# A change to a kernel

A Trainium2 kernel in Tile. Each change is traced through the code before it is run; then its result is given, and at the end why.

## The inputs

From the reference program:

~~~python
D_MODEL = 2048
BATCH = 1
SEQ = 512
DEPTH = 1
N_MIXERS = 3
GRID_W = 64
BRANCH_W = D_MODEL
NORM_EPS = 1e-6
POOL_WINDOWS = (2, 4, 8, 16)
N_POOL_GROUPS = 4
POOL_GROUP_DIM = BRANCH_W // N_POOL_GROUPS
GLA_HEADS = 4
GLA_KEY_W = D_MODEL // 2
GLA_VAL_W = BRANCH_W
GLA_DK = GLA_KEY_W // GLA_HEADS
GLA_DV = GLA_VAL_W // GLA_HEADS
GLA_LOWRANK = 16
GLA_TAU = 16.0
GLA_CHUNK = 64
ATTN_HEAD_DIM = 128
ATTN_HEADS = BRANCH_W // ATTN_HEAD_DIM
ATTN_KV_HEADS = 4
ATTN_GROUP = ATTN_HEADS // ATTN_KV_HEADS
ATTN_Q_W = ATTN_HEADS * ATTN_HEAD_DIM
ATTN_KV_W = ATTN_KV_HEADS * ATTN_HEAD_DIM
ATTN_BLOCK = 128
ROPE_AXIS_DIM = ATTN_HEAD_DIM // 2
ROPE_THETA = 10000.0
HEAD_DIM = 64
A_Q_HEADS = 12
A_KV_HEADS = 4
A_GROUP = A_Q_HEADS // A_KV_HEADS
WINDOW = 128
BLOCK = 128
B_HEADS = 12
C_HEADS = 4
C_HEAD_DIM = 128
MEM_TOKENS = 256
N_BRANCHES = 3
A_WIDTH = A_Q_HEADS * HEAD_DIM
A_KV_WIDTH = A_KV_HEADS * HEAD_DIM
B_WIDTH = B_HEADS * HEAD_DIM
C_WIDTH = C_HEADS * C_HEAD_DIM
def setup_inputs(seed=0):
    out = dict(first_inputs(seed))
    for name, value in second_inputs(seed + 1).items():
        if name != "x":
            out[name + "_2"] = value
    return out
def setup_inputs(seed=0):
    import zlib
    import numpy as np
    out = dict(_drawn_inputs(seed))
    spreads = {}
    factors = {'b_mod': 4.053,
     'pool_scale': 2.941,
     'norm_gain_2': 8.0,
     'mem_norm_gain_2': 8.0,
     'q_gain_a_2': 8.0,
     'k_gain_a_2': 8.0,
     'sinks_a_2': 200.0,
     'q_gain_b_2': 8.0,
     'k_gain_b_2': 8.0,
     'q_gain_c_2': 8.0,
     'k_gain_c_2': 8.0}
    for name, (base, spread) in spreads.items():
        noise = np.random.default_rng([zlib.crc32(name.encode()), seed]).standard_normal(out[name].shape)
        drawn = base * np.exp(spread * noise) if base else spread * noise
        out[name] = __import__('jax').numpy.asarray(drawn.astype(out[name].dtype))
    for name, factor in factors.items():
        out[name] = (out[name] * factor).astype(out[name].dtype)
    return out
~~~

## The kernel

This version passes the check below. Parts that the changes do not touch are left out, as marked.

~~~python
import numpy as np
from contextlib import ExitStack
import concourse.bass as bass
import concourse.tile as tile
from concourse import mybir
F32 = mybir.dt.float32
F32R = mybir.dt.float32r
AF = mybir.ActivationFunctionType
ALU = mybir.AluOpType
AX = mybir.AxisListType
PSUM = bass.MemoryType.PSUM
P = 128
D = 2048
T = 512
NT = T // P
NK = D // P
MEM = 256
EPS = 1e-6
NEG = -1e30
POOL_WINDOWS = (2, 4, 8, 16)
SLOPES = [float(v) for v in np.exp2(np.float32(-8.0) * np.arange(1, 13, dtype=np.float32) / np.float32(12))]
R_BMOD, R_C, R_PS, R_NG, R_MG, R_QA, R_KA, R_QB, R_KB, R_QC, R_KC = 0, 48, 64, 80, 96, 112, 113, 114, 115, 116, 117
NROWS = 118
QA, KA, VA, ZA, QB, KB, VB, ZB, FB, GL = 0, 768, 1024, 1280, 2048, 2816, 3584, 4352, 5120, 6156
class Stream:
    def __init__(self, nc, plan, raw, hl, bufs, ahead):
        self.nc, self.plan, self.hlp = nc, plan, hl
        self.raw, self.bufs, self.out = raw, bufs, 0
        self.ahead = ahead
        self.nd = self.ns = 0
        self.raws, self.ready, self.queue = {}, [], []
        self.gemv = None
    def _dma(self):
        pool, w, row0, kc, n, segs, key = self.plan[self.nd]
        raw = self.raw.tile([P, 1024], F32, tag="raw", name="raw")
        v = raw[:, : kc * n].rearrange("p (j n) -> p j n", n=n)
        for c0, m, d0 in segs:
            src = w[row0 : row0 + kc * P, c0 : c0 + m].rearrange("(j p) n -> p j n", p=P)
            self.nc.sync.dma_start(v[:, :, d0 : d0 + m], src)
        self.raws[self.nd] = v
        self.out += 1
        self.nd += 1
    def pump(self):
        while self.nd < len(self.plan) and self.out < self.bufs:
            self._dma()
    def _piece(self):
        if not self.queue:
            self.pump()
            if self.ns >= self.nd:
                return False
            pool, w, row0, kc, n, segs, key = self.plan[self.ns]
            v = self.raws.pop(self.ns)
            self.ns += 1
            if key is None:
                h = kc // 2
                self.queue = [(pool, v[:, :h, :], None, False), (pool, v[:, h:, :], None, True)]
            else:
                self.queue = [(pool, v, key, True)]
        pool, v, key, last = self.queue.pop(0)
        if key is None:
            kc, n = v.shape[1], v.shape[2]
            hi = self.hlp.tile([P, 512], F32R, tag="whi", name="whi")
            lo = self.hlp.tile([P, 512], F32R, tag="wlo", name="wlo")
            h3 = hi[:, : kc * n].rearrange("p (j n) -> p j n", n=n)
            l3 = lo[:, : kc * n].rearrange("p (j n) -> p j n", n=n)
            self.nc.scalar.copy(h3, v)
            self.nc.vector.tensor_tensor(out=l3, in0=v, in1=h3.bitcast(F32), op=ALU.subtract)
            self.ready.append((h3, l3))
        else:
            self.gemv(key, v)
        if last:
            self.out -= 1
            self.pump()
        return True
    def whole(self):
        self.pump()
        self.ns += 1
        return self.raws.pop(self.ns - 1)
    def done(self):
        self.out -= 1
        self.pump()
    def fill(self, n):
        while len(self.ready) < n and self._piece():
            pass
    def take(self, n=1):
        self.fill(n + self.ahead)
        r, self.ready = self.ready[:n], self.ready[n:]
        return r
def build(tc, nc, x, vecs, bgate, fg, sinks, bforget, w_mod, w_pin, w_grp, w_pout, mem, w_in, w_kv,
          w_ba, w_bb, w_bc, w_out, ident, tri, dmask, rel, csel, edge, out):
    es = ExitStack()
    with es:
        _build(es, tc, nc, x, vecs, bgate, fg, sinks, bforget, w_mod, w_pin, w_grp, w_pout, mem, w_in, w_kv,
               w_ba, w_bb, w_bc, w_out, ident, tri, dmask, rel, csel, edge, out)
def _build(es, tc, nc, x, vecs, bgate, fg, sinks, bforget, w_mod, w_pin, w_grp, w_pout, mem, w_in, w_kv,
           w_ba, w_bb, w_bc, w_out, ident, tri, dmask, rel, csel, edge, out):
    V, S, PE = nc.vector, nc.scalar, nc.tensor
    mult, add, sub, vmax, vmin = ALU.mult, ALU.add, ALU.subtract, ALU.max, ALU.min
    def r32(ap):
        return ap.bitcast(F32)
    plan = []
    def ent(w, kp, segs, n=512, kc=2, pool="S", key=None, row0=None):
        plan.append((pool, w, kp * kc * P if row0 is None else row0, kc, n, segs, key))
    for kp in range(8):
        for c in range(2):
            ent(w_kv, kp, [(512 * c, 512, 0)])
    for kp in range(8):
        ent(w_pin, kp, [(0, 512, 0)])
        ent(w_pin, kp, [(512, 384, 0)], n=384)
    shifts = [(k, c) for k in range(NK) for c in range(2)]
    def plan_shift(n):
        for k, c in shifts[:n]:
            ent(w_mod, 0, [(1024 * c, 1024, 0)], n=1024, kc=1, row0=k * P, key=("s", c, k))
        del shifts[:n]
    for r in range(2):
        ent(w_pin, 0, [(896, 128, 0)], n=128, kc=8, row0=1024 * r)
        plan_shift(2)
    def plan_group(w, segs, n=512, grp=None, gate=None, shift=0):
        for kp in range(8):
            if gate is not None:
                ent(w_mod, kp, [(4096 + 512 * gate, 512, 0)], key=("g", gate, kp))
            ent(w, kp, segs, n=n)
            plan_shift(shift)
            if grp is not None and kp in (3, 6):
                plan_grp(grp, kp == 6)
    def plan_grp(g, half):
        ent(w_grp, 0, [(0, 512, 0)], row0=512 * g + 256 * half)
    for g in (2, 3):
        plan_group(w_pin, [(512 * g, 512, 0)], grp=g - 2, shift=2)
    plan_grp(2, 0)
    plan_grp(2, 1)
    for g in range(4):
        plan_group(w_pin, [(2048 + 512 * g, 512, 0)], grp=3 if g == 0 else None)
    for cg in range(4):
        plan_group(w_pout, [(512 * cg, 512, 0)], gate=cg)
    CG = [(5120, 346), (5466, 346), (5812, 344)]
    for c0, n in CG:
        plan_group(w_in, [(c0, n, 0)], n=n)
    for a in range(2):
        plan_group(w_in, [(QA + 384 * a, 384, 0), (KA + 128 * a, 128, 384)])
        plan_group(w_in, [(VA + 128 * a, 128, 0), (ZA + 384 * a, 384, 128)])
    for b in range(3):
        plan_group(w_in, [(QB + 256 * b, 256, 0), (KB + 256 * b, 256, 256)])
        plan_group(w_in, [(VB + 256 * b, 256, 0), (ZB + 256 * b, 256, 256)])
    BR = [(w_ba, 0, 3), (w_bb, 6, 3), (w_bc, 12, 2)]
    def plan_branch(cg, i):
        w, _, npair = BR[i]
        for kp in range(npair):
            ent(w, kp, [(512 * cg, 512, 0)])
    for cg in range(4):
        for i in range(3):
            plan_group(w_in, [(GL + 2048 * i + 512 * cg, 512, 0)])
        for i in range(3):
            plan_branch(cg, i)
    for cg in range(4):
        plan_group(w_out, [(512 * cg, 512, 0)])
    mod_plan = [("G", w_mod, j2 * 256, 2, 512, [(2048 + 512 * q, 512, 0)], ("h", q, j2)) for q in range(4) for j2 in range(8)]
    base = es.enter_context(tc.tile_pool(name="base", bufs=1))
    rawp = es.enter_context(tc.tile_pool(name="rawp", bufs=3))
    hlp = es.enter_context(tc.tile_pool(name="hlp", bufs=4))
    psp = es.enter_context(tc.tile_pool(name="psp", bufs=1, space=PSUM))
    drp = es.enter_context(tc.tile_pool(name="drp", bufs=1, space=bass.MemoryType.DRAM))
    xg_d = drp.tile([T, D], F32, name="xg_d")
    idf = base.tile([P, P], F32, name="idf")
    cols = base.tile([P, NROWS], F32, name="cols")
    gains = base.tile([P, 4], F32, name="gains")
    ones = base.tile([P, P], F32, name="ones")
    csil = base.tile([P, NK], F32, name="csil")
    r12 = base.tile([P, NT], F32, name="r12")
    r1 = base.tile([P, NT], F32, name="r1")
    st2 = base.tile([P, 2, 4, NT], F32, name="st2")
    def bank(tag, name=None):
        return psp.tile([P, 512], F32, tag=tag, name=name or tag)
    st = Stream(nc, plan, rawp, hlp, 3, 2)
    lanes = [[], []]
    credit = [0.0, 0.0]
    def advance(lane=0):
        side = lanes[lane]
        while side:
            try:
                next(side[0][0])
                return
            except StopIteration:
                side.pop(0)
    def step():
        for lane, side in enumerate(lanes):
            if side:
                credit[lane] += side[0][1]
                while side and credit[lane] >= 1:
                    credit[lane] -= 1
                    advance(lane)
    def drain(lane=0):
        while lanes[lane]:
            advance(lane)
    def aside(gen, rate=1.0, lane=0):
        lanes[lane].append((gen, rate))
    def mm(ps, lhsT, rhs, start=False, stop=False):
        PE.matmul(ps, lhsT=lhsT, rhs=rhs, start=start, stop=stop)
    def mm3(ps, sh, sl, mh, ml, start, stop):
        mm(ps, sh, mh, start=start)
        mm(ps, sh, ml)
        mm(ps, sl, mh, stop=stop)
    def tile_steps(banks, k0, one, first, last, evac):
        if last:
            halves = st.take(2)
            hc = halves[0][0].shape[1]
            for b, ps in enumerate(banks):
                for i, (wh, wl) in enumerate(halves):
                    for j in range(hc):
                        one(ps, b, k0 + i * hc + j, wh[:, j, :], wl[:, j, :], first and i + j == 0, i == 1 and j == hc - 1)
                        if (j % 2 or j == hc - 1) and (i == 0 or j < hc - 1):
                            step()
                if evac is not None:
                    evac(b, ps)
                step()
        else:
            for i in range(2):
                ((wh, wl),) = st.take(1)
                hc = wh.shape[1]
                for b, ps in enumerate(banks):
                    for j in range(hc):
                        one(ps, b, k0 + i * hc + j, wh[:, j, :], wl[:, j, :], first and i + j == 0, False)
                    step()
    def chan_tile(banks, k0, ah, al, first, last, evac=None):
        def one(ps, b, k, wh, wl, start, stop):
            c = slice(b * P, (b + 1) * P)
            mm3(ps, wh[:, c], wl[:, c], ah[k], al[k], start, stop)
        tile_steps(banks, k0, one, first, last, evac)
    def tok_tile(banks, k0, ah, al, first, last, n=512, evac=None):
        def one(ps, b, k, wh, wl, start, stop):
            c = slice(b * P, (b + 1) * P)
            mm3(ps[:, :n], ah[k][:, c], al[k][:, c], wh[:, :n], wl[:, :n], start, stop)
        tile_steps(banks, k0, one, first, last, evac)
    def rsqrt(pool, y, ss, inv, n):
        a = pool.tile([P, n], F32, tag="rs_a", name="rs_a", bufs=2)
        t = pool.tile([P, n], F32, tag="rs_t", name="rs_t", bufs=2)
        V.tensor_scalar(out=a, in0=ss, scalar1=inv, scalar2=EPS, op0=mult, op1=add)
        S.activation(t, a, AF.Sqrt)
        V.reciprocal(y, t)
        V.tensor_tensor(out=t, in0=y, in1=y, op=mult)
        V.tensor_tensor(out=t, in0=t, in1=a, op=mult)
        V.tensor_scalar(out=t, in0=t, scalar1=-0.5, scalar2=1.5, op0=mult, op1=add)
        V.tensor_tensor(out=y, in0=y, in1=t, op=mult)
    M4 = ["m0", "m1", "m2", "m3"]
    S4 = ["s0", "s1", "s2", "s3"]
    kvp = ExitStack()
    kvpool = kvp.enter_context(tc.tile_pool(name="kvp", bufs=1))
    mkv = kvpool.tile([P, 2, 1024], F32, name="mkv")
    yhs = ExitStack()
    yhp = yhs.enter_context(tc.tile_pool(name="yhp", bufs=1))
    xq = [yhp.tile([P, 4, T], F32, tag=f"yh{q}", name=f"xq{q}") for q in range(4)]
    xnT = [xq[k // 4][:, k % 4, :] for k in range(NK)]
    p0 = ExitStack()
    a0 = p0.enter_context(tc.tile_pool(name="a0", bufs=1))
    mod = Stream(nc, mod_plan, p0.enter_context(tc.tile_pool(name="gp", bufs=9)), None, 9, 0)
    rows = a0.tile([P, P], F32, name="rows")
    def nat(w, i, q, tag):
        t = base.tile([P, T], F32, tag=tag, name="nat")
        nc.sync.dma_start(t, w[i * P : (i + 1) * P, q * T : (q + 1) * T])
        return t
    nc.sync.dma_start(idf, ident)
    mems = [[nat(mem, i, 0, f"h_h{4 * i}")] for i in range(2)]
    nc.sync.dma_start(rows[:NROWS, :], vecs)
    st.pump()
    for q in range(1, 4):
        for i in range(2):
            mems[i].append(nat(mem, i, q, f"h_h{4 * i + q}"))
    V.memset(ones, 1.0)
    b = bank("s3")
    PE.transpose(b[:, :NROWS], rows[:NROWS, :], idf[:NROWS, :NROWS])
    V.tensor_copy(cols, b[:, :NROWS])
    nb = [0]
    def next_bank():
        nb[0] += 1
        return bank(S4[nb[0] % 3])
    memt = []
    def mem_pair(cp):
        b = next_bank()
        mh = a0.tile([P, 2, MEM], F32R, tag="memh", name="memh", bufs=4)
        ml = a0.tile([P, 2, MEM], F32R, tag="meml", name="meml", bufs=4)
        for c in range(2):
            k = 2 * cp + c
            for i in range(2):
                PE.transpose(b[:, c * MEM + i * P : c * MEM + (i + 1) * P], mems[i][k // 4][:, (k % 4) * P : (k % 4 + 1) * P], idf)
        for c in range(2):
            k = 2 * cp + c
            g = cols[:, R_MG + k : R_MG + k + 1]
            S.activation(mh[:, c, :], b[:, c * MEM : (c + 1) * MEM], AF.Copy, scale=g)
            V.scalar_tensor_tensor(out=ml[:, c, :], in0=b[:, c * MEM : (c + 1) * MEM], scalar=g, in1=r32(mh[:, c, :]), op0=mult, op1=sub)
            memt.append((mh[:, c, :], ml[:, c, :]))
    mem_pair(0)
    S.activation(csil, cols[:, R_C : R_C + NK], AF.Silu)
    bsc1 = a0.tile([P, NK], F32, name="bsc1")
    V.tensor_scalar(out=bsc1, in0=cols[:, R_BMOD + 16 : R_BMOD + 32], scalar1=1.0, scalar2=None, op0=add)
    for i, (r, d) in enumerate(((R_QA, 64), (R_QB, 64), (R_QC, 128))):
        V.tensor_scalar(out=gains[:, i : i + 1], in0=cols[:, r : r + 1], scalar1=float(np.float32(d) ** np.float32(-0.5)),
                        scalar2=None, op0=mult)
    mem_pair(1)
    ssq = a0.tile([P, 6, 4], F32, name="ssq")
    ssx = a0.tile([P, 6], F32, name="ssx")
    rx = a0.tile([P, 6], F32, name="rx")
    xts = [[] for _ in range(NT)]
    def squares(ts, i):
        for q, t in enumerate(ts):
            junk = a0.tile([P, T], F32, tag="junk", name="junk")
            S.activation(junk, t, AF.Square, accum_out=ssq[:, i, q : q + 1])
            if q % 2:
                yield
    def x_prep():
        for tt in range(NT + 1):
            if tt < NT:
                yield from squares(xts[tt], tt)
                V.tensor_reduce(out=ssx[:, tt : tt + 1], in_=ssq[:, tt, :], axis=AX.X, op=add)
                rsqrt(a0, rx[:, tt : tt + 1], ssx[:, tt : tt + 1], 1.0 / D, 1)
                yield
# ... lines 316 to 318 left out
            if tt:
                for q in range(4):
                    b = next_bank()
                    for c in range(4):
                        PE.transpose(b[:, c * P : (c + 1) * P], xts[tt - 1][q][:, c * P : (c + 1) * P], idf)
                    (V.tensor_copy if q % 2 else S.copy)(xq[q][:, :, (tt - 1) * P : tt * P], b.rearrange("p (c t) -> p c t", t=P))
                    yield
    def mem_scales():
        for i in range(2):
            yield from squares(mems[i], 4 + i)
        V.tensor_reduce(out=ssx[:, 4:6], in_=ssq[:, 4:6, :], axis=AX.X, op=add)
        rsqrt(a0, rx[:, 4:6], ssx[:, 4:6], 1.0 / D, 2)
    h_h, h_l = [], []
    colb = bank("s3", "colb")
    accs = {}
    more = {}
    def gemv(key, v):
        kind, g, j2 = key
        if kind != "h":
            more[kind](g, j2, v)
            return
        if j2 == 0:
            accs[g] = [a0.tile([P, 512], F32, tag=f"acc{e}", name="acc", bufs=2) for e in range(2)]
        for e in range(2):
# ... lines 343 to 346 left out
            else:
                V.scalar_tensor_tensor(out=acc, in0=v[:, e, :], scalar=w, in1=acc, op0=mult, op1=add)
    def col_sums(g):
        for q in range(4):
            for e in range(2):
                mm(colb[:, 4 * g + q : 4 * g + q + 1], accs[g][e][:, q * P : (q + 1) * P], ones[:, 0:1], start=e == 0, stop=e == 1)
    def make_xs(k):
        scl = a0.tile([P, 1], F32, tag="scl", name="scl", bufs=4)
        V.tensor_tensor(out=scl, in0=colb[:, k : k + 1], in1=bsc1[:, k : k + 1], op=add)
        S.activation(xnT[k], xnT[k], AF.Copy, scale=scl)
        S.copy(h_h[k], xnT[k])
    made = [0]
    def modulation():
        for q in range(5):
            for j in range(8):
# ... lines 362 to 364 left out
                k = 4 * q - 4 + j
                if q and j < 4:
                    make_xs(k)
                    yield
                if q and 1 <= j < 5:
                    V.tensor_tensor(out=h_l[k - 1], in0=xnT[k - 1], in1=r32(h_h[k - 1]), op=sub)
                    made[0] += 1
                    yield
            if q < 4:
                col_sums(q)
    st.gemv = mod.gemv = gemv
    mb = [[bank(M4[2 * c]), bank(M4[2 * c + 1])] for c in range(2)]
    def ev_mem(c):
        def ev(i, ps):
            V.tensor_scalar(out=mkv[:, i, c * 512 : (c + 1) * 512], in0=ps, scalar1=rx[:, 4 + i : 5 + i], scalar2=None, op0=mult)
        return ev
    def mem_one(ps, b, k, wh, wl, start, stop):
        c = slice(b * P, (b + 1) * P)
        mm3(ps, memt[k][0][:, c], memt[k][1][:, c], wh, wl, start, stop)
    for kp in range(8):
        if kp < 6:
            mem_pair(kp + 2)
        for c in range(2):
# ... lines 388 to 393 left out
            if i == 1:
                aside(x_prep(), 0.9)
                aside(mem_scales(), 0.5)
            if i == 7:
                aside(modulation(), 0.25, 1)
            if i == 12:
                drain()
                h_h.extend(base.tile([P, T], F32R, tag=f"h_h{k}", name=f"h_h{k}") for k in range(NK))
                h_l.extend(base.tile([P, T], F32R, tag=f"h_l{k}", name=f"h_l{k}") for k in range(NK))
            tile_steps(mb[c], 2 * kp, mem_one, kp == 0, kp == 7, ev_mem(c))
    mod.bufs = 9
    def pace(rate):
        lanes[1][0] = (lanes[1][0][0], rate)
    ub = [bank(t) for t in M4]
    u1 = [bank(t) for t in S4[:3]]
    for kp in range(8):
        while made[0] <= 2 * kp + 1:
            advance(1)
        if kp == 0:
            pace(0.7)
        chan_tile(ub, 2 * kp, h_h, h_l, kp == 0, kp == 7)
        chan_tile(u1, 2 * kp, h_h, h_l, kp == 0, kp == 7)
    drain(1)
    p0.close()
    ys = ExitStack()
    yp = ys.enter_context(tc.tile_pool(name="yp", bufs=1))
    yr = [yp.tile([P, T], F32, tag=f"yl{k}", name=f"yr{k}") for k in range(NK)]
    y_h, y_l = [None] * NK, [None] * NK
    p1 = ExitStack()
    a1 = p1.enter_context(tc.tile_pool(name="a1", bufs=1))
    ups = [a1.tile([P, 4, 528], F32, name=f"up{i}") for i in range(2)]
    edg = a1.tile([P, 4, 2, 8], F32, name="edg")
    nc.sync.dma_start(edg, edge)
    for up in ups:
        V.memset(up[:, :, 0:8], 0.0)
        V.memset(up[:, :, 520:528], 0.0)
    def evac_u(g):
        def ev(b, ps):
            S.copy(ups[g % 2][:, b, 8:520], ps)
        return ev
    def pooled(i, cp, ph, pl):
        up = ups[i % 2]
        w = POOL_WINDOWS[i]
        for c in range(2):
            ct = 2 * cp + c
            o = 8 - w // 2
            src, s0, span = up[:, ct, :], o, 1
            while span < w:
                n = T + w - 2 * span
                t = a1.tile([P, 528], F32, tag=f"tr{span % 3}", name="tr", bufs=1)
                V.tensor_tensor(out=t[:, :n], in0=src[:, s0 : s0 + n], in1=src[:, s0 + span : s0 + span + n], op=add)
                src, s0 = t, 0
                span *= 2
                if span < w:
                    yield
            hw = w // 2
            V.tensor_tensor(out=src[:, :hw], in0=src[:, :hw], in1=edg[:, i, 0, :hw], op=mult)
            if hw > 1:
                V.tensor_tensor(out=src[:, T - hw + 1 : T], in0=src[:, T - hw + 1 : T], in1=edg[:, i, 1, : hw - 1], op=mult)
            praw = a1.tile([P, T], F32, tag="praw", name="praw", bufs=2)
            V.scalar_tensor_tensor(out=praw, in0=src[:, :T], scalar=1.0 / w, in1=up[:, ct, 8:520], op0=mult, op1=sub)
            S.copy(ph[c], praw)
            V.tensor_tensor(out=pl[c], in0=praw, in1=r32(ph[c]), op=sub)
            yield
    grp_banks = {}
    def new_pool(i, cp):
        ph = [a1.tile([P, T], F32R, tag=f"ph{c}", name="ph") for c in range(2)]
        pl = [a1.tile([P, T], F32R, tag=f"pl{c}", name="pl") for c in range(2)]
        aside(pooled(i, cp, ph, pl), 0.32)
        return ph, pl
    def grp_tile(i, cp, pool):
        drain()
        if cp == 0:
            grp_banks[i] = [bank(t) for t in S4]
        chan_tile(grp_banks[i], 0, pool[0], pool[1], cp == 0, cp == 1)
    def grp_out(i):
        for ct in range(4):
            k = 4 * i + ct
            S.activation(yr[k], grp_banks[i][ct], AF.Copy, scale=cols[:, R_PS + k : R_PS + k + 1])
            yield
    def evac_g(g):
        yh = yhp.tile([P, 4, T], F32R, tag=f"yh{g}", name=f"y_h{g}")
        def ev(b, ps):
            k = 4 * g + b
            y_h[k] = yh[:, b, :]
            sg = a1.tile([P, T], F32, tag="sg", name="sg", bufs=2)
            S.activation(sg, ps, AF.Silu)
            V.tensor_tensor(out=sg, in0=yr[k], in1=sg, op=mult)
            S.copy(y_h[k], sg)
            y_l[k] = yp.tile([P, T], F32R, tag=f"yl{k}", name=f"y_l{k}")
            V.tensor_tensor(out=y_l[k], in0=sg, in1=r32(y_h[k]), op=sub)
        return ev
    def pool_loop(evac, grp=None):
        banks = [bank(t) for t in M4]
        if grp is not None:
            pool = new_pool(grp, 0)
        for kp in range(8):
            chan_tile(banks, 2 * kp, h_h, h_l, kp == 0, kp == 7, evac=evac)
            if grp is not None and kp == 3:
                grp_tile(grp, 0, pool)
                pool = new_pool(grp, 1)
            if grp is not None and kp == 6:
                grp_tile(grp, 1, pool)
                aside(grp_out(grp), 0.5)
    sacc = [a1.tile([P, 1024], F32, name=f"sacc{c}") for c in range(2)]
    def shift_part(c, k, v):
        w, v = csil[:, k : k + 1], v[:, 0, :]
        if k == 0:
            V.tensor_scalar(out=sacc[c], in0=v, scalar1=w, scalar2=None, op0=mult)
        else:
            V.scalar_tensor_tensor(out=sacc[c], in0=v, scalar=w, in1=sacc[c], op0=mult, op1=add)
    more["s"] = shift_part
    shf = a1.tile([P, NK], F32, name="shf")
    def add_shift():
        for k in range(NK + 1):
            if k < NK:
                S.activation(xnT[k], xnT[k], AF.Identity, bias=shf[:, k : k + 1])
                S.copy(h_h[k], xnT[k])
            if k:
                V.tensor_tensor(out=h_l[k - 1], in0=xnT[k - 1], in1=r32(h_h[k - 1]), op=sub)
            yield
    gacc = {}
    def gate_part(cg, kp, v):
        if kp == 0:
            gacc[cg] = yp.tile([P, 512], F32, tag="gacc", name="gacc", bufs=2)
        for j in range(2):
            k = 2 * kp + j
            if k == 0:
                V.tensor_scalar(out=gacc[cg], in0=v[:, j, :], scalar1=csil[:, k : k + 1], scalar2=None, op0=mult)
            else:
                V.scalar_tensor_tensor(out=gacc[cg], in0=v[:, j, :], scalar=csil[:, k : k + 1], in1=gacc[cg], op0=mult, op1=add)
    more["g"] = gate_part
    for b in range(4):
        evac_u(0)(b, ub[b])
    for b in range(3):
        evac_u(1)(b, u1[b])
    ub = [bank("s3")]
    for r in range(2):
        chan_tile(ub, 8 * r, h_h, h_l, r == 0, r == 1, evac=lambda b, ps: evac_u(1)(3, ps))
    for g in (2, 3):
        pool_loop(evac_u(g), grp=g - 2)
    pool = new_pool(2, 0)
    sb = bank("m0", "shb")
    for k in range(NK):
        mm(sb[:, k : k + 1], sacc[k // 8][:, (k % 8) * P : (k % 8 + 1) * P], ones[:, 0:1], start=True, stop=True)
    V.tensor_tensor(out=shf, in0=sb[:, 0:NK], in1=cols[:, R_BMOD : R_BMOD + NK], op=add)
    grp_tile(2, 0, pool)
    pool = new_pool(2, 1)
    aside(add_shift(), 1.0, 1)
    grp_tile(2, 1, pool)
    aside(grp_out(2), 0.5)
    while lanes[1]:
        advance(1)
    for g in range(4):
        pool_loop(evac_g(g), grp=3 if g == 0 else None)
    pob = [bank(t) for t in M4]
    for kp in range(6):
        tok_tile(pob, 2 * kp, y_h, y_l, kp == 0, False)
    drain()
    p1.close()
    p2 = ExitStack()
    a2 = p2.enter_context(tc.tile_pool(name="a2", bufs=1))
    fgr = a2.tile([P, D], F32, name="fgr")
    nc.sync.dma_start(fgr, fg.partition_broadcast(P))
    bgr = a2.tile([P, D], F32, name="bgr")
    nc.sync.dma_start(bgr, bgate.partition_broadcast(P))
    def new_x(cg, ts, xrs, xgs):
        for tt in range(NT + 1):
            if tt < NT:
                V.tensor_tensor(out=xrs[tt], in0=ts[tt], in1=xrs[tt], op=add)
                xgs.append(a2.tile([P, 512], F32, tag=f"xg{tt}", name="xg"))
                V.tensor_tensor(out=xgs[tt], in0=xrs[tt], in1=fgr[:, cg * 512 : (cg + 1) * 512], op=mult)
            if tt:
                S.activation(ts[tt - 1], xrs[tt - 1], AF.Square, accum_out=st2[:, 0, cg, tt - 1 : tt])
                S.activation(ts[tt - 1], xgs[tt - 1], AF.Square, accum_out=st2[:, 1, cg, tt - 1 : tt])
            yield
    def transp_hn(cg, xgs):
        yield
        yield
        for ct in range(4):
            k = 4 * cg + ct
            b = bank(S4[ct])
            for tt in range(NT):
                PE.transpose(b[:, tt * P : (tt + 1) * P], xgs[tt][:, ct * P : (ct + 1) * P], idf)
            g = cols[:, R_NG + k : R_NG + k + 1]
            S.activation(h_h[k], b, AF.Copy, scale=g)
            V.scalar_tensor_tensor(out=h_l[k], in0=b, scalar=g, in1=r32(h_h[k]), op0=mult, op1=sub)
            yield
        for tt in range(NT):
            nc.sync.dma_start(xg_d[tt * P : (tt + 1) * P, cg * 512 : (cg + 1) * 512], xgs[tt])
    def row_scales():
        ssum = a2.tile([P, 2, NT], F32, name="ssum")
        for q in range(2):
            V.tensor_tensor(out=ssum[:, q, :], in0=st2[:, q, 0, :], in1=st2[:, q, 1, :], op=add)
            for cg in (2, 3):
                V.tensor_tensor(out=ssum[:, q, :], in0=ssum[:, q, :], in1=st2[:, q, cg, :], op=add)
        rsqrt(a2, r1, ssum[:, 0, :], 1.0 / D, NT)
        V.tensor_tensor(out=ssum[:, 1, :], in0=ssum[:, 1, :], in1=r1, op=mult)
        V.tensor_tensor(out=ssum[:, 1, :], in0=ssum[:, 1, :], in1=r1, op=mult)
        rsqrt(a2, r12, ssum[:, 1, :], 1.0 / D, NT)
        V.tensor_tensor(out=r12, in0=r12, in1=r1, op=mult)
        yield
    for cg in range(4):
        banks = [bank(t) for t in M4] if cg else pob
        xrs = []
        xgs = []
        grow = a2.tile([P, 512], F32, tag="grow", name="grow", bufs=2)
        ts = []
        def ev(tt, ps, cg=cg, grow=grow, ts=ts, xrs=xrs, xgs=xgs):
            t = a2.tile([P, 512], F32, tag=f"t{tt}", name="t")
            V.tensor_tensor(out=t, in0=ps, in1=grow, op=mult)
            ts.append(t)
            if tt == NT - 1:
                aside(new_x(cg, ts, xrs, xgs), 0.3)
        for kp in range(0 if cg else 6, 8):
            if kp == 6:
                drain()
                for tt in range(NT):
                    xr = a2.tile([P, 512], F32, tag=f"xr{tt}", name="xr")
                    nc.sync.dma_start(xr, x[tt * P : (tt + 1) * P, cg * 512 : (cg + 1) * 512])
                    xrs.append(xr)
            if kp == 7:
                gp = bank("s3", "gps")
                mm(gp, ones, gacc[cg], start=True, stop=True)
                V.tensor_tensor(out=grow, in0=gp, in1=bgr[:, cg * 512 : (cg + 1) * 512], op=add)
            tok_tile(banks, 2 * kp, y_h, y_l, kp == 0, kp == 7, evac=ev)
        aside(transp_hn(cg, xgs), 0.3)
    aside(row_scales(), 0.25)
    c0, n0 = CG[0]
    cb = [bank(t) for t in M4]
    for kp in range(6):
        tok_tile(cb, 2 * kp, h_h, h_l, kp == 0, False, n=n0)
    drain()
    p2.close()
    ys.close()
    yhs.close()
    us = ExitStack()
    uraw_p = us.enter_context(tc.tile_pool(name="uraw", bufs=1))
    ur = [uraw_p.tile([P, T], F32, tag=f"ur{k}", name=f"ur{k}") for k in range(NK)]
    p3 = ExitStack()
    a3 = p3.enter_context(tc.tile_pool(name="a3", bufs=1))
    idr = a3.tile([P, P], F32R, name="idr")
    S.copy(idr, idf)
    dmf = a3.tile([P, P], F32, name="dmf")
    nc.sync.dma_start(dmf, dmask)
    dmr = a3.tile([P, P], F32R, name="dmr")
    S.copy(dmr, dmf)
    rels = a3.tile([P, 256], F32, name="rels")
    nc.sync.dma_start(rels, rel)
    csl = a3.tile([P, 12], F32, name="csl")
    nc.sync.dma_start(csl, csel)
    snk = a3.tile([P, 12], F32, name="snk")
    nc.sync.dma_start(snk, sinks.partition_broadcast(P))
    bfg = a3.tile([P, 12], F32, name="bfg")
    nc.sync.dma_start(bfg, bforget.partition_broadcast(P))
    def new_qk():
        return a3.tile([P, NT, 524], F32, tag="qk", name="qk")
    def new_vz():
        return a3.tile([P, NT, 512], F32, tag="vz", name="vz")
    def scaled(i, dst, src, tt):
        if i % 2:
            S.activation(dst, src, AF.Copy, scale=r12[:, tt : tt + 1])
        else:
            V.tensor_scalar(out=dst, in0=src, scalar1=r12[:, tt : tt + 1], scalar2=None, op0=mult)
    def head_norm(t, c0, nh, d, k0=None, kdup=None):
        w = nh * d
        nt = t.shape[1]
        ss = a3.tile([P, nt, nh], F32, tag="hss", name="hss", bufs=2)
        rr = a3.tile([P, nt, nh], F32, tag="hrr", name="hrr", bufs=2)
        for tt in range(nt):
            sq = a3.tile([P, 512], F32, tag="sq", name="sq", bufs=2)
            S.activation(sq[:, :w], t[:, tt, c0 : c0 + w], AF.Square)
            V.tensor_reduce(out=ss[:, tt, :], in_=sq[:, :w].rearrange("p (h d) -> p h d", d=d), axis=AX.X, op=add)
            yield
        fl = lambda q: q.rearrange("p a b -> p (a b)")
        rsqrt(a3, fl(rr), fl(ss), 1.0 / d, nt * nh)
        yield
        for tt in range(nt):
            nq = nh if kdup is None else k0
            v = t[:, tt, c0 : c0 + nq * d].rearrange("p (h d) -> p h d", d=d)
            V.tensor_tensor(out=v, in0=v, in1=rr[:, tt, :nq].unsqueeze(2).to_broadcast([P, nq, d]), op=mult)
            if kdup is not None:
                nk = nh - k0
                kv = t[:, tt, c0 + nq * d : c0 + w].rearrange("p (h d) -> p h d", d=d)
                for e in range(2):
                    V.tensor_tensor(out=kdup[tt][:, :, e, :], in0=kv, in1=rr[:, tt, k0:].unsqueeze(2).to_broadcast([P, nk, d]), op=mult)
            yield
    nside = [0]
    def transp_split(srcs, hi, lo, gain):
        b = bank(S4[2 + nside[0] % 2])
        nside[0] += 1
        for i, s in enumerate(srcs):
            PE.transpose(b[:, i * P : (i + 1) * P], s, idf)
        n = len(srcs) * P
        S.activation(hi, b[:, :n], AF.Copy, scale=gain)
        V.scalar_tensor_tensor(out=lo, in0=b[:, :n], scalar=gain, in1=r32(hi), op0=mult, op1=sub)
    qkh = a3.tile([P, 6, T], F32R, name="qkh")
    qkl = a3.tile([P, 6, T], F32R, name="qkl")
    vhl = a3.tile([P, 2048], F32R, name="vhl")
    mov = a3.tile([P, T], F32R, name="mov")
    ct2 = a3.tile([P, T], F32R, name="ct2")
    def forget(qk):
        lf = a3.tile([P, 512], F32, tag="pt", name="lf", bufs=2).rearrange("p (t h) -> p t h", t=NT)
        trs = a3.tile([P, T], F32, tag="sq", name="trs", bufs=2)
        nc.sync.dma_start(trs, tri)
        V.memset(lf, 0.0)
        xl = a3.tile([P, NT, 12], F32, name="xl")
        el = a3.tile([P, NT, 12], F32, name="el")
        V.tensor_tensor(out=xl, in0=qk[:, :, 0:12], in1=bfg.unsqueeze(1).to_broadcast([P, NT, 12]), op=add)
        S.activation(el, xl, AF.Abs)
        S.activation(el, el, AF.Exp, scale=-1.0)
        wl = a3.tile([P, NT, 12], F32, name="wl")
        fl = a3.tile([P, NT, 12], F32, name="fl")
        V.tensor_scalar(out=wl, in0=el, scalar1=1.0, scalar2=None, op0=add)
        V.scalar_tensor_tensor(out=fl, in0=wl, scalar=-1.0, in1=el, op0=add, op1=sub)
# ... lines 709 to 712 left out
        V.tensor_tensor(out=fl, in0=fl, in1=wl, op=mult)
        V.tensor_tensor(out=el, in0=el, in1=fl, op=sub)
        V.scalar_tensor_tensor(out=lf[:, :, 0:12], in0=xl, scalar=0.0, in1=el, op0=vmin, op1=sub)
# ... lines 716 to 727 left out
        V.tensor_tensor(out=mov[32:64, :], in0=b[32:64, :], in1=r32(mov[32:64, :]), op=sub)
        S.copy(ct2[64:128, :], b[64:128, :])
        V.tensor_tensor(out=ct2[96:128, :], in0=b[96:128, :], in1=r32(ct2[96:128, :]), op=sub)
        yield
    def split_v(srcs, dst, d):
        for i, s in enumerate(srcs):
            dv = dst[i]
            S.copy(dv[:, :, :d], s)
            V.tensor_tensor(out=dv[:, :, d:], in0=s, in1=r32(dv[:, :, :d]), op=sub)
    def attend(kind, unit, qk, vz):
# ... lines 738 to 779 left out
        hs, its = {}, {}
        def head_state(h):
            if h not in hs:
                s = {}
                s["nm"] = a3.tile([P, NT], F32, tag="nm", name="nm", bufs=3)
                s["den"] = a3.tile([P, NT], F32, tag="den", name="den", bufs=3)
                if kind == "B":
                    s["cs"] = a3.tile([P, T], F32R, tag="cst", name="cst", bufs=2)
                    S.activation(s["cs"], r32(ct2), AF.Copy, scale=csl[:, h0 + h : h0 + h + 1])
                hs[h] = s
            return hs[h]
        def release(h):
            s = hs[h]
            if kind == "C":
                V.reciprocal(s["den"], s["den"])
                un_[0] = a3.tile([P, NT, P], F32, tag="un", name="un", bufs=2)
                V.tensor_tensor(out=un_[0], in0=s["o"].rearrange("p (q e) -> p q e", q=NT),
                                in1=s["den"].unsqueeze(2).to_broadcast([P, NT, d]), op=mult)
            else:
                s["src"] = mkv[:, 1, 256 * (h % 2) : 256 * (h % 2) + 256].rearrange("p (q e) -> p q e", q=NT)
                V.tensor_reduce(out=s["src"], in_=s["o"].rearrange("p (q two e) -> p q e two", q=NT, two=2), axis=AX.X, op=add)
        def finish(h):
# ... lines 802 to 807 left out
            if kind == "A":
                se = a3.tile([P, NT], F32, tag="se", name="se", bufs=2)
# ... lines 810 to 812 left out
            if h % 2 == 0:
                un_[0] = a3.tile([P, NT, P], F32, tag="un", name="un", bufs=2)
            u = un_[0][:, :, 64 * (h % 2) : 64 * (h % 2) + 64]
            V.tensor_tensor(out=u, in0=s["src"], in1=s["den"].unsqueeze(2).to_broadcast([P, NT, d]), op=mult)
# ... lines 817 to 819 left out
        def s0(e):
# ... lines 821 to 838 left out
            pt = a3.tile([P, 512], F32, tag="pt", name="pt", bufs=2)
# ... lines 840 to 858 left out
        def s2(e):
            h, segs = items[e]
            n = segs[-1][1] + segs[-1][2]
            pt = its[e]
            b = bank("s2")
            for i in range(n // P):
                PE.transpose(b[:, i * P : (i + 1) * P], pt[:, i * P : (i + 1) * P], idf)
            ph = a3.tile([P, 512], F32R, tag="pth", name="pth", bufs=2)
            pl = a3.tile([P, 512], F32R, tag="ptl", name="ptl", bufs=2)
            S.copy(ph[:, :n], b[:, :n])
            V.tensor_tensor(out=pl[:, :n], in0=b[:, :n], in1=r32(ph[:, :n]), op=sub)
            its[e] = (ph, pl)
# ... lines 871 to 892 left out
        def flush(e, force=False):
            for q in pend:
                q[2] += 1
            if pend and (force or pend[0][2] > 1):
                un, chunk, _ = pend.pop(0)
                b = bank(S4[(e + 1) % 2])
                for tt in range(NT):
                    PE.transpose(b[:, tt * P : (tt + 1) * P], un[:, tt, :], idf)
                V.tensor_copy(ur[chunk], b)
# ... lines 902 to 928 left out
    def mem_keys():
        yield from head_norm(mkv, 0, 4, 128)
        for h in range(4):
            transp_split([mkv[:, m, h * P : (h + 1) * P] for m in range(2)], kch[:, h, :], kcl[:, h, :], cols[:, R_KC : R_KC + 1])
            yield
    qk, vz = new_qk(), new_vz()
    def ev0(tt, ps):
        scaled(tt, qk[:, tt, 0:346], ps[:, :346], tt)
    def ev1(tt, ps):
        scaled(tt, qk[:, tt, 346:524], ps[:, :178], tt)
        scaled(tt + 1, vz[:, tt, 0:168], ps[:, 178:346], tt)
    def ev2(tt, ps):
        scaled(tt, vz[:, tt, 168:512], ps[:, :344], tt)
    rrow = mkv[:, 0, :T]
    def r_row():
        dg = a3.tile([P, 512], F32, tag="pt", name="dg", bufs=2)
        for tt in range(NT):
            V.tensor_scalar(out=dg[:, tt * P : (tt + 1) * P], in0=idf, scalar1=r12[:, tt : tt + 1], scalar2=None, op0=mult)
        yield
        yield
        b = bank("s1")
        mm(b, ones, dg, start=True, stop=True)
        S.copy(rrow, b)
        yield
    def proj(dst, last):
        banks = [bank(t) for t in M4]
        def ev(tt, ps):
            scaled(tt, dst[:, tt, 0:512], ps, tt)
        for kp in range(8):
            if last and kp == 7:
                drain()
            tok_tile(banks, 2 * kp, h_h, h_l, kp == 0, kp == 7, evac=ev)
    aside(mem_keys(), 0.2)
    for kp in (6, 7):
# ... lines 963 to 967 left out
        for kp in range(8):
# ... lines 969 to 979 left out
    def split_u():
        for k in list(range(12, 16)) + list(range(12)):
            S.copy(u_h[k], ur[k])
            V.tensor_tensor(out=u_l[k], in0=ur[k], in1=r32(u_h[k]), op=sub)
            yield
# ... lines 985 to 987 left out
    def set_banks():
        nbk[0] += 1
        return [bank(t) for t in (S4 if nbk[0] > 2 and nbk[0] % 2 else M4)]
    def new_g(i, ct):
        if i == 1:
            return a4.tile([P, T], F32, tag=f"g{ct}", name="g")
        return uraw_p.tile([P, T], F32, tag=f"gx{ct}" if i == 0 else f"ur{12 + ct}", name="g")
    def logits(cg, i):
        nonlocal a4
        banks = set_banks()
        def ev(ct, ps):
            g = new_g(i, ct)
            gt[i, ct] = g
            V.tensor_tensor(out=g, in0=ps, in1=rrow, op=mult)
            S.activation(g, g, AF.Sigmoid)
        for kp in range(8):
            if cg == 0 and i == 1 and kp == 7:
                drain()
                p3.close()
                a4 = p4.enter_context(tc.tile_pool(name="a4", bufs=1))
                u_h.extend(a4.tile([P, T], F32R, name=f"u_h{k}") for k in range(NK))
                u_l.extend(a4.tile([P, T], F32R, name=f"u_l{k}") for k in range(NK))
                aside(split_u(), 0.4)
            chan_tile(banks, 2 * kp, h_h, h_l, kp == 0, kp == 7, evac=ev)
    def branch(cg, i):
        banks = set_banks()
        _, k0, npair = BR[i]
        def ev(ct, ps):
            g = gt[i, ct]
            if i == 0:
                y = g if cg == 3 else uraw_p.tile([P, T], F32, tag=f"ur{4 * cg + ct}", name="yraw")
                V.tensor_tensor(out=y, in0=ps, in1=g, op=mult)
                yt[4 * cg + ct] = y
            else:
                y = yt[4 * cg + ct]
                V.tensor_tensor(out=g, in0=ps, in1=g, op=mult)
                V.tensor_tensor(out=y, in0=y, in1=g, op=add)
        for kp in range(npair):
            chan_tile(banks, k0 + 2 * kp, u_h, u_l, kp == 0, kp == npair - 1, evac=ev)
    def split_ys(ks):
        for k in ks:
            S.copy(h_h[k], yt[k])
            V.tensor_tensor(out=h_l[k], in0=yt[k], in1=r32(h_h[k]), op=sub)
            yield
# ... lines 1032 to 1050 left out
        def ev(tt, ps, cg=cg, xs=xs):
            V.scalar_tensor_tensor(out=xs[tt], in0=xs[tt], scalar=r1[:, tt : tt + 1], in1=ps, op0=mult, op1=add)
            nc.sync.dma_start(out[tt * P : (tt + 1) * P, cg * 512 : (cg + 1) * 512], xs[tt])
        for kp in range(8):
# ... lines 1055 to 1092 left out
def kernel(**inputs):
    import concourse.bacc as bacc
    from concourse.bass_utils import run_bass_kernel_spmd
    nc = bacc.Bacc("TRN2", target_bir_lowering=False, num_devices=1, dynamic_dma_scratch_size=1024)
    arrays = {k: np.ascontiguousarray(a) for k, a in host_arrays(inputs).items()}
    aps = {k: nc.dram_tensor(k, a.shape, mybir.dt.from_np(a.dtype), kind="ExternalInput").ap() for k, a in arrays.items()}
    o = nc.dram_tensor("out_0_dram", (T, D), F32, kind="ExternalOutput").ap()
    with tile.TileContext(nc) as tc:
        with tc.manual_schedule():
            build(tc, nc, out=o, **aps)
    r = run_bass_kernel_spmd(nc, [arrays], core_ids=[0])
    return r.results[0]["out_0_dram"].reshape(1, T, D)
~~~

## The check

Each version is built for the chip and then run in the instruction-level simulator with its race detector on. The run must end, and the outputs must be finite and agree with the reference within bounds. A version can fail by a data race, a semaphore race, a deadlock, NaN or inf, wrong values, a read of memory that it has not written, or a refusal by the build. The simulator fills memory that was never written with NaN and refuses most reads of bytes that still belong to an earlier tile. Tile gives a tile its slot at its first write; tiles of one tag take their slots in the order in which the code first writes them, while other ready work may be reordered; a deadlock over slots is found when the kernel is built.

## Change 1, to the kernel above

~~~diff
--- before.py
+++ after.py
@@ -115,22 +115,17 @@
     for r in range(2):
         ent(w_pin, 0, [(896, 128, 0)], n=128, kc=8, row0=1024 * r)
         plan_shift(2)
-    def plan_group(w, segs, n=512, grp=None, gate=None, shift=0):
+    GRP = {2: {2: (0, 0), 4: (0, 1), 7: (1, 0)}, 3: {2: (1, 1), 4: (2, 0), 6: (2, 1)}, 4: {3: (3, 0), 6: (3, 1)}}
+    def plan_group(w, segs, n=512, grp={}, gate=None, shift=0):
         for kp in range(8):
             if gate is not None:
                 ent(w_mod, kp, [(4096 + 512 * gate, 512, 0)], key=("g", gate, kp))
             ent(w, kp, segs, n=n)
             plan_shift(shift)
-            if grp is not None and kp in (3, 6):
-                plan_grp(grp, kp == 6)
-    def plan_grp(g, half):
-        ent(w_grp, 0, [(0, 512, 0)], row0=512 * g + 256 * half)
-    for g in (2, 3):
-        plan_group(w_pin, [(512 * g, 512, 0)], grp=g - 2, shift=2)
-    plan_grp(2, 0)
-    plan_grp(2, 1)
-    for g in range(4):
-        plan_group(w_pin, [(2048 + 512 * g, 512, 0)], grp=3 if g == 0 else None)
+            if kp in grp:
+                ent(w_grp, 0, [(0, 512, 0)], row0=512 * grp[kp][0] + 256 * grp[kp][1])
+    for g in range(2, 8):
+        plan_group(w_pin, [(512 * g, 512, 0)], grp=GRP.get(g, {}), shift=2)
     for cg in range(4):
         plan_group(w_pout, [(512 * cg, 512, 0)], gate=cg)
     CG = [(5120, 346), (5466, 346), (5812, 344)]
@@ -432,35 +427,35 @@
             S.copy(ups[g % 2][:, b, 8:520], ps)
         return ev
     def pooled(i, cp, ph, pl):
-        up = ups[i % 2]
+        up = ups[i % 2][:, 2 * cp : 2 * cp + 2, :]
         w = POOL_WINDOWS[i]
-        for c in range(2):
-            ct = 2 * cp + c
-            o = 8 - w // 2
-            src, s0, span = up[:, ct, :], o, 1
-            while span < w:
-                n = T + w - 2 * span
-                t = a1.tile([P, 528], F32, tag=f"tr{span % 3}", name="tr", bufs=1)
-                V.tensor_tensor(out=t[:, :n], in0=src[:, s0 : s0 + n], in1=src[:, s0 + span : s0 + span + n], op=add)
-                src, s0 = t, 0
-                span *= 2
-                if span < w:
-                    yield
-            hw = w // 2
-            V.tensor_tensor(out=src[:, :hw], in0=src[:, :hw], in1=edg[:, i, 0, :hw], op=mult)
-            if hw > 1:
-                V.tensor_tensor(out=src[:, T - hw + 1 : T], in0=src[:, T - hw + 1 : T], in1=edg[:, i, 1, : hw - 1], op=mult)
-            praw = a1.tile([P, T], F32, tag="praw", name="praw", bufs=2)
-            V.scalar_tensor_tensor(out=praw, in0=src[:, :T], scalar=1.0 / w, in1=up[:, ct, 8:520], op0=mult, op1=sub)
-            S.copy(ph[c], praw)
-            V.tensor_tensor(out=pl[c], in0=praw, in1=r32(ph[c]), op=sub)
-            yield
+        src, s0, span = up, 8 - w // 2, 1
+        while span < w:
+            n = T + w - 2 * span
+            t = a1.tile([P, 2, 528], F32, tag=f"tr{span % 3}", name="tr", bufs=1)
+            V.tensor_tensor(out=t[:, :, :n], in0=src[:, :, s0 : s0 + n], in1=src[:, :, s0 + span : s0 + span + n], op=add)
+            src, s0 = t, 0
+            span *= 2
+            yield
+        hw = w // 2
+        e0 = edg[:, i, 0, :hw].unsqueeze(1).to_broadcast([P, 2, hw])
+        V.tensor_tensor(out=src[:, :, :hw], in0=src[:, :, :hw], in1=e0, op=mult)
+        if hw > 1:
+            e1 = edg[:, i, 1, : hw - 1].unsqueeze(1).to_broadcast([P, 2, hw - 1])
+            V.tensor_tensor(out=src[:, :, T - hw + 1 : T], in0=src[:, :, T - hw + 1 : T], in1=e1, op=mult)
+        praw = a1.tile([P, 2, T], F32, tag="praw", name="praw")
+        V.scalar_tensor_tensor(out=praw, in0=src[:, :, :T], scalar=1.0 / w, in1=up[:, :, 8:520], op0=mult, op1=sub)
+        yield
+        S.copy(ph, praw)
+        yield
+        V.tensor_tensor(out=pl, in0=praw, in1=r32(ph), op=sub)
+        yield
     grp_banks = {}
     def new_pool(i, cp):
-        ph = [a1.tile([P, T], F32R, tag=f"ph{c}", name="ph") for c in range(2)]
-        pl = [a1.tile([P, T], F32R, tag=f"pl{c}", name="pl") for c in range(2)]
-        aside(pooled(i, cp, ph, pl), 0.32)
-        return ph, pl
+        ph = a1.tile([P, 2, T], F32R, tag="ph", name="ph")
+        pl = a1.tile([P, 2, T], F32R, tag="pl", name="pl")
+        aside(pooled(i, cp, ph, pl), 0.3)
+        return [ph[:, c, :] for c in range(2)], [pl[:, c, :] for c in range(2)]
     def grp_tile(i, cp, pool):
         drain()
         if cp == 0:
@@ -483,18 +478,20 @@
             y_l[k] = yp.tile([P, T], F32R, tag=f"yl{k}", name=f"y_l{k}")
             V.tensor_tensor(out=y_l[k], in0=sg, in1=r32(y_h[k]), op=sub)
         return ev
-    def pool_loop(evac, grp=None):
+    pool = [None]
+    def pool_loop(evac, grp={}, at=None):
         banks = [bank(t) for t in M4]
-        if grp is not None:
-            pool = new_pool(grp, 0)
         for kp in range(8):
+            if at is not None and kp == at[0]:
+                at[1]()
             chan_tile(banks, 2 * kp, h_h, h_l, kp == 0, kp == 7, evac=evac)
-            if grp is not None and kp == 3:
-                grp_tile(grp, 0, pool)
-                pool = new_pool(grp, 1)
-            if grp is not None and kp == 6:
-                grp_tile(grp, 1, pool)
-                aside(grp_out(grp), 0.5)
+            if kp in grp:
+                i, cp = grp[kp]
+                grp_tile(i, cp, pool[0])
+                if cp:
+                    aside(grp_out(i), 0.5)
+                if (i, cp) not in ((2, 1), (3, 1)):
+                    pool[0] = new_pool(i + cp, 1 - cp)
     sacc = [a1.tile([P, 1024], F32, name=f"sacc{c}") for c in range(2)]
     def shift_part(c, k, v):
         w, v = csil[:, k : k + 1], v[:, 0, :]
@@ -527,25 +524,24 @@
         evac_u(0)(b, ub[b])
     for b in range(3):
         evac_u(1)(b, u1[b])
+    pool[0] = new_pool(0, 0)
     ub = [bank("s3")]
     for r in range(2):
         chan_tile(ub, 8 * r, h_h, h_l, r == 0, r == 1, evac=lambda b, ps: evac_u(1)(3, ps))
-    for g in (2, 3):
-        pool_loop(evac_u(g), grp=g - 2)
-    pool = new_pool(2, 0)
-    sb = bank("m0", "shb")
-    for k in range(NK):
-        mm(sb[:, k : k + 1], sacc[k // 8][:, (k % 8) * P : (k % 8 + 1) * P], ones[:, 0:1], start=True, stop=True)
-    V.tensor_tensor(out=shf, in0=sb[:, 0:NK], in1=cols[:, R_BMOD : R_BMOD + NK], op=add)
-    grp_tile(2, 0, pool)
-    pool = new_pool(2, 1)
-    aside(add_shift(), 1.0, 1)
-    grp_tile(2, 1, pool)
-    aside(grp_out(2), 0.5)
+    def begin_shift():
+        sb = bank("s3", "shb")
+        for k in range(NK):
+            mm(sb[:, k : k + 1], sacc[k // 8][:, (k % 8) * P : (k % 8 + 1) * P], ones[:, 0:1], start=True, stop=True)
+        V.tensor_tensor(out=shf, in0=sb[:, 0:NK], in1=cols[:, R_BMOD : R_BMOD + NK], op=add)
+        aside(add_shift(), 0.5, 1)
+    pool_loop(evac_u(2), grp=GRP[2])
+    pool_loop(evac_u(3), grp=GRP[3], at=(7, begin_shift))
+    pool[0] = new_pool(3, 0)
+    pool_loop(evac_g(0), grp=GRP[4])
     while lanes[1]:
         advance(1)
-    for g in range(4):
-        pool_loop(evac_g(g), grp=3 if g == 0 else None)
+    for g in range(1, 4):
+        pool_loop(evac_g(g))
     pob = [bank(t) for t in M4]
     for kp in range(6):
         tok_tile(pob, 2 * kp, y_h, y_l, kp == 0, False)
~~~

### Trace

1. The diff, hunk by hunk.
- Plan: `plan_grp` goes; `GRP` maps (group, kp) to (i, half); `for g in range(2, 8)` plans `w_pin` with `shift=2`. Touches the stream order.
- `pooled`/`new_pool`: both channels of a pair are handled at once. Tags `tr1`, `tr2` become [P,2,528], `praw` [P,2,T] with one slot, `ph`/`pl` [P,2,T]; yields are added.
- `pool_loop`: `pool` becomes a one-element list; `at` is a callback; `grp_tile` runs at the `GRP` trips and starts the next `new_pool`.
- Driver: `new_pool(0, 0)` moves before the `s3` tile. `begin_shift` takes `bank("s3", "shb")` instead of `m0`, at kp 7 of group 3, and queues `add_shift` on lane 1 at 0.5. The drain of lane 1 moves behind `evac_g(0)`.

2. Stream order. Does the plan agree with the takes? The plan gives w_grp (0,0), (0,1), (1,0) after kp 2, 4, 7 of g=2; (1,1), (2,0), (2,1) after kp 2, 4, 6 of g=3; (3,0), (3,1) after kp 3, 6 of g=4. The loops run with `GRP[2]`, `GRP[3]`, `GRP[4]` and call `grp_tile` after `chan_tile` at the same kp. Columns `512 * g` for g=4..7 equal the old `2048 + 512 * g`. The orders agree.

3. Successor pools. `new_pool(i + cp, 1 - cp)` maps (0,0)→(0,1)→(1,0)→(1,1)→(2,0)→(2,1). (2,1) and (3,1) are excluded and (3,0) is started by hand. Each `grp_tile` drains lane 0 before it uses `pool[0]`, so its `ph`/`pl` writers have been emitted.

4. The `ups` buffers. Is `ups[0]` overwritten too early? `evac_u(2)` writes at kp 7 of g=2; pooled(0,1) is drained at kp 4. `evac_u(3)` writes `ups[1]` at kp 7 of g=3; pooled(1,1) is drained at kp 2. pooled(2,0) begins at kp 2 of g=3, after group 2 was written. pooled(1,0) begins at kp 4 of g=2, after `evac_u(1)(3, ps)`. Closed.

5. Shapes in `pooled`. For w=16: o=0, span 1 gives n=526, span 2 gives 524, span 4 gives 520, span 8 gives 512. Reads at span 1 end at 0+1+526=527, inside 528. `e0` is [P,2,hw] by a zero step. `praw` reads `src[:, :, :T]`. The operands are SBUF fp32 tensors on the Vector engine and the shapes match. The tags alternate tr1, tr2, tr1, tr2, so no step reads the tile it writes. `S.copy(ph, praw)` precedes the subtraction that reads `ph`.

6. Space at this phase, bytes per partition.
- h_h/h_l 65536, raw 12288, hlp 16384, base small about 1744, mkv 8192, yh 32768, yl 32768, gacc 4096: 173776.
- a1: ups 16896, edg 256, tr 8448 (was 4224), praw 4096, ph and pl 8192, sg 4096, sacc 8192, shf 64: 50240.
- Total 224016. The Trainium skill's SBUF page gives 224 KiB active, 229376 bytes, with a default scratch of 16 KiB; the kernel sets `dynamic_dma_scratch_size=1024`, and the old version already needs about 219792, above 224 KiB less 16 KiB. With a 1024-byte scratch the limit is about 228,200, and about 4,100 bytes stay free. Nothing printed contradicts a fit.

7. Is `sacc` complete at `begin_shift`? Shifts: 4 in the r loop, 16 in g=2, leaving 12 in g=3 at kp 0..5. They precede the kp 6 weights in the plan, and kp 6 has been taken before kp 7, so all gemv pieces are emitted. Complete.

8. Does `add_shift` keep ahead of its consumers? An ordinary trip takes two one-k pieces. `tile_steps` calls `step()` 2×4=8 times; the last trip gives 2 per bank, also 8. At 0.5 that is 4 advances a trip. In program order, kp 7 of g=3 emits k=0..3 for h_h and 0..2 for h_l, while its matmuls read k=14, 15. kp 0 of `evac_g(0)` needs k=0, 1; before trip j, h_l is done to 4j+2 and 2j+1 is needed. Ahead everywhere. All 17 advances end before `evac_g(0)` writes tag `yh0` at kp 7. Leaving the shift out of u is unchanged: pooled minus itself removes a constant.

9. PSUM bank s3. Who still owns it when `sb = bank("s3", "shb")` is first written? At kp 4 of g=3, `grp_tile(2,0)` sets `grp_banks[2] = [bank(t) for t in S4]`, so `grp_banks[2][3]` holds s3. At kp 6 `grp_tile(2,1)` finishes the accumulation, then `aside(grp_out(2), 0.5)` only queues the reader. `(2, 1)` is excluded from `new_pool`. No `step()` or `drain()` lies between that and the next trip, where `at[1]()` runs before `chan_tile`. So the 16 matmuls into `shb` are emitted while all four reads `S.activation(yr[k], grp_banks[i][ct], ...)` are unemitted.

10. Slot consequence. `psp` has `bufs=1`, and a slot returns when all accessors of its tile are done. `shb` therefore needs `grp_out(2)` at ct=3. That read comes on the fourth lane 0 advance, about the eighth step of kp 7, all behind the shb matmuls in the text.

11. Can the reader overtake on its own engine? Lane 1 starts at once at 0.5, so `add_shift` k=0 is emitted by the second step, ahead of grp_out ct=3. Its `S.activation(xnT[k], ..., bias=shf[:, k : k + 1])` waits for `V.tensor_tensor(out=shf, in0=sb...)`, which waits for the shb matmuls, which wait for s3. The Scalar engine is strict FIFO by the Trainium skill's tensor-engine page, so grp_out ct=3 cannot pass add_shift k=0 if the two are scheduled in that order. The ring is: PE shb → ACT grp_out ct=3 → ACT add_shift k=0 → DVE shf → PE shb.

12. Does scheduling dissolve it? The build runs under `tc.manual_schedule()`. If the written order holds per engine, the cycle is certain and is found at slot allocation. Only if ct=3 is moved ahead of shb and of add_shift on the Scalar queue would it run. grp_out ct=3 itself needs only the finished bank, so a freely reordering scheduler could do that; the printed text does not settle it.

13. Other S4 reuses. `grp_tile` calls `drain()` before `bank(t) for t in S4`, so (1,0), (2,0), (3,0) find their banks' readers emitted. At (0,0), u1 and the `s3` tile are already evacuated. In `transp_hn` and `gps` later, a `drain()` at kp 6 precedes. Only `begin_shift` opens an s bank with its reader still queued; the old code used `m0`, whose `evac_u(3)` readers were emitted.

14. Weighing. Stream order, buffers, shapes, space and shift pacing close. The s3 cycle is the only fault, met when slots are assigned. The forecast is a deadlock over the single s3 slot, with a remaining chance that reordering lets the version pass.

Verdict before the run: it deadlocks (chance of passing: 14 in 100).

### Result

The version deadlocked.

~~~text
DeadlockException: Deadlock detected!
Tile raw_2669 (needed by I-2670, InstDMACopy from kernel.py::39) is waiting for a slot of tag 'raw' (without tag= or offset=, a tile's tag is its name) of pool 'rawp' (bufs=3); all of that tag's slots are held by raw_2551, raw_2589, raw_2617.
Tile shb_2643 (needed by I-2644, InstMatmult from kernel.py::193) is waiting for a slot of tag 's3' of pool 'psp' (bufs=1); all of that tag's slots are held by s3_2486.
If the tiles on a line above must be live at the same time, raise bufs= for their tag or give some of them another tag.
  line 1096, in kernel: with tile.TileContext(nc) as tc:
~~~

## Trying a fix

Steps 9 to 11 found this: `shb_2643`, needed by I-2644, waits for tag `s3`, held by `s3_2486`, that is `grp_banks[2][3]`, whose reader is still queued. The raw line likely follows from that stall. The repair is to emit `grp_out(2)` before `begin_shift` writes its bank.

~~~diff
--- before.py
+++ after.py
@@ -530,4 +530,5 @@
         chan_tile(ub, 8 * r, h_h, h_l, r == 0, r == 1, evac=lambda b, ps: evac_u(1)(3, ps))
     def begin_shift():
+        drain()
         sb = bank("s3", "shb")
         for k in range(NK):
~~~

`drain()` emits the four `grp_out(2)` reads ahead of the shb matmuls and of `add_shift`, so they wait only for finished accumulations and `s3` comes free. Lane 1 is not touched, and `grp_banks[3]` takes `s3` only after the `shf` read. No tile is added, so the space total of step 6 stands. A second fault hidden behind the deadlock remains possible, but the stream order, buffers and shift pacing agree on recount. Chance of passing: 88 in 100.

The patched version passed the check.

The pass confirms that writing the queued readers before `sb` frees the slot; the version was not run on a chip. The patch cures the fault: `add_shift` still starts at kp 7 of group 3. It gives up spreading the `grp_out(2)` reads over the steps of that trip. The same `drain()` directly before `at[1]()` in `pool_loop` would do as well, since one loop passes `at`.

## Why change 1 failed

The rule comes from the code and the message: a one-slot tag cannot be reopened ahead of its former tile's readers when those readers sit behind work that needs the new tile. Before the change `shb` took `m0`, whose `evac_u(3)` readers were already written when it was opened, so no queued generator stood between the old tile and the new one.

On a chip. The build stops while the instructions are being ordered, so no program exists and nothing reaches a chip.

The trace in hindsight. The forecast of a deadlock was right. Step 9 decided it, by placing the queued `grp_out(2)` behind the shb matmuls; steps 10 and 11 closed the ring.

The open doubt in step 12, that "a freely reordering scheduler could do that", is settled: the build did not move the reader ahead. The trace did not name the VectorE stall behind `shf`, which likely explains the raw line of the message.

The trace named no second fault, and the patched version showed none in the check.

To carry over. When a change opens a new tile of a tag whose slots are all held, as with this `bufs=1` bank, check that every reader of the tile that must give up its slot is already written, or at least that none stands behind work that needs the new tile. Look for such readers in side work that is still queued in generators.
